# A change to a kernel

A Trainium2 kernel in Tile for eight cores. Each change is traced through the code before it is run; then its result is given, and at the end why.

## The inputs

From the reference program:

~~~python
D_MODEL = 1024
BATCH = 1
SEQ = 512
DEPTH = 1
HEAD_DIM = 64
ROPE_DIM = HEAD_DIM // 4
ROPE_THETA = 500000.0
DIFF_HEADS = 4
DIFF_V_DIM = 2 * HEAD_DIM
NSA_HEADS = 8
NSA_KV_HEADS = 2
NSA_GROUP = NSA_HEADS // NSA_KV_HEADS
N_BRANCH = 3
CMP_BLOCK = 32
CMP_STRIDE = 16
CMP_HIDDEN = 4 * HEAD_DIM
SEL_BLOCK = 64
SEL_TOP_N = 16
WINDOW = 512
D_FF = 2816
Q_BLOCK = 128
SEL_Q_CHUNK = 64
MIX_WIDTH = DIFF_HEADS * DIFF_V_DIM + NSA_HEADS * HEAD_DIM
IN_SIZES = (DIFF_HEADS * 2 * HEAD_DIM, DIFF_HEADS * 2 * HEAD_DIM, DIFF_HEADS * DIFF_V_DIM,
            NSA_HEADS * HEAD_DIM) + (NSA_KV_HEADS * HEAD_DIM,) * 6 + (NSA_HEADS * N_BRANCH,)
IN_WIDTH = sum(IN_SIZES)
EPS = 1e-6
NEG_INF = -1e30
FORCE_SCORE = 1e9
kernel_name = "hymba_diffattn_nsa_macaron_layer"
_drawn_inputs = setup_float32
def setup_float32(seed: int = 0) -> dict:
    key = jax.random.key(0)
    ks = jax.random.split(key, 26)
    f32 = jnp.float32
    L = DEPTH
    def w(k, shape, fan_in):
        return jax.random.normal(k, shape, f32) * fan_in ** -0.5
    def gain(k, n):
        return 1.0 + 0.1 * jax.random.normal(k, (L, n), f32)
    return {
        'x': jax.random.normal(ks[0], (BATCH, SEQ, D_MODEL), f32),
        'ff1_norm_pre': gain(ks[1], D_MODEL),
        'ff1_w_gate': w(ks[2], (L, D_MODEL, D_FF), D_MODEL),
        'ff1_w_up': w(ks[3], (L, D_MODEL, D_FF), D_MODEL),
        'ff1_w_down': w(ks[4], (L, D_FF, D_MODEL), D_FF),
        'ff1_norm_post': gain(ks[5], D_MODEL),
        'mix_norm_pre': gain(ks[6], D_MODEL),
        'w_in': w(ks[7], (L, D_MODEL, IN_WIDTH), D_MODEL),
        'lambda_q1': 0.1 * jax.random.normal(ks[8], (L, HEAD_DIM), f32),
        'lambda_k1': 0.1 * jax.random.normal(ks[9], (L, HEAD_DIM), f32),
        'lambda_q2': 0.1 * jax.random.normal(ks[10], (L, HEAD_DIM), f32),
        'lambda_k2': 0.1 * jax.random.normal(ks[11], (L, HEAD_DIM), f32),
        'diff_subln': gain(ks[12], DIFF_V_DIM),
        'cmp_pe_k': 0.1 * jax.random.normal(ks[13], (L, CMP_BLOCK, HEAD_DIM), f32),
        'cmp_k_w1': w(ks[14], (L, CMP_BLOCK * HEAD_DIM, CMP_HIDDEN), CMP_BLOCK * HEAD_DIM),
        'cmp_k_w2': w(ks[15], (L, CMP_HIDDEN, HEAD_DIM), CMP_HIDDEN),
        'cmp_pe_v': 0.1 * jax.random.normal(ks[16], (L, CMP_BLOCK, HEAD_DIM), f32),
        'cmp_v_w1': w(ks[17], (L, CMP_BLOCK * HEAD_DIM, CMP_HIDDEN), CMP_BLOCK * HEAD_DIM),
        'cmp_v_w2': w(ks[18], (L, CMP_HIDDEN, HEAD_DIM), CMP_HIDDEN),
        'w_out': w(ks[19], (L, MIX_WIDTH, D_MODEL), MIX_WIDTH),
        'mix_norm_post': gain(ks[20], D_MODEL),
        'ff2_norm_pre': gain(ks[21], D_MODEL),
        'ff2_w_gate': w(ks[22], (L, D_MODEL, D_FF), D_MODEL),
        'ff2_w_up': w(ks[23], (L, D_MODEL, D_FF), D_MODEL),
        'ff2_w_down': w(ks[24], (L, D_FF, D_MODEL), D_FF),
        'ff2_norm_post': gain(ks[25], D_MODEL),
    }
def setup_float32(seed=0):
    import zlib
    import numpy as np
    out = dict(_drawn_inputs(seed))
    spreads = {}
    factors = {'lambda_k1': 8.0, 'lambda_q2': 8.0, 'cmp_pe_k': 8.0}
    for name, (base, spread) in spreads.items():
        noise = np.random.default_rng([zlib.crc32(name.encode()), seed]).standard_normal(out[name].shape)
        drawn = base * np.exp(spread * noise) if base else spread * noise
        out[name] = jnp.asarray(drawn.astype(out[name].dtype))
    for name, factor in factors.items():
        out[name] = (out[name] * factor).astype(out[name].dtype)
    return out
def setup_inputs():
    return {k: jnp.asarray(v).astype(jnp.bfloat16) for k, v in setup_float32(0).items()}
~~~

## The kernel

This version passes the check below. Parts that the changes do not touch are left out, as marked.

~~~python
import math
import ml_dtypes
import numpy as np
import concourse.bass as bass
from concourse import mybir
BF = mybir.dt.bfloat16
F32 = mybir.dt.float32
ACT = mybir.ActivationFunctionType
ALU = mybir.AluOpType
AX = mybir.AxisListType
G = [list(range(8))]
NEG = -1e30
LAM_INIT = 0.8 - 0.6 * math.exp(-0.3 * 0)
SHARD4 = ("core_b", "hbm")
def input_shard_spec():
    return {
        "ff1_w_gate": (None, None, SHARD4),
        "ff1_w_up": (None, None, SHARD4),
        "ff1_w_down": (None, SHARD4, None),
        "ff2_w_gate": (None, None, SHARD4),
        "ff2_w_up": (None, None, SHARD4),
        "ff2_w_down": (None, SHARD4, None),
    }
def _consts():
    p = np.arange(128)
    tri_s = np.where(p[None, :] > p[:, None], NEG, 0.0)
    tri_t = np.where(p[:, None] > p[None, :], NEG, 0.0)
    perm = np.zeros((128, 128))
    for b in (0, 64):
        for i in range(8):
            perm[b + i + 8, b + i] = 1.0
            perm[b + i, b + i + 8] = 1.0
    pos = np.arange(512, dtype=np.float64)
    inv = 500000.0 ** (-np.arange(0, 16, 2, dtype=np.float64) / 16)
    ang = pos[None, :] * inv[:, None]
    c = np.ones((128, 512))
    s = np.zeros((128, 512))
    for b in (0, 64):
        c[b : b + 8] = np.cos(ang)
        c[b + 8 : b + 16] = np.cos(ang)
        s[b : b + 8] = -np.sin(ang)
        s[b + 8 : b + 16] = np.sin(ang)
    cm = np.zeros((128, 512))
    t = np.arange(512)
    for j in range(31):
        cm[j] = np.where(16 * j + 31 <= t, 0.0, NEG)
    cm[31] = np.where(t < 31, 0.0, NEG)
    cm[32:] = NEG
    big = np.concatenate([tri_s, tri_t, perm, c, s, cm], axis=1)
    return np.eye(128).astype(ml_dtypes.bfloat16), big.astype(ml_dtypes.bfloat16)
def kernel(tc, ins, outs):
    nc = tc.nc
    out = outs[0]
    sync, act, dve, pool, pe = nc.sync, nc.scalar, nc.vector, nc.gpsimd, nc.tensor
    ident_np, big_np = _consts()
    ident_d = nc.inline_tensor(ident_np, name="c_ident")
    big_d = nc.inline_tensor(big_np, name="c_big")
    with tc.sbuf_pool(name="sb", bufs=1) as sb, tc.psum_pool(name="ps", bufs=8) as pp:
        def T(shape, dt, name, tag=None, bufs=1):
            return sb.tile(shape, dt, name=name, tag=tag or name, bufs=bufs)
        p1cm = tc.sbuf_pool(name="p1", bufs=1)
        p1 = p1cm.__enter__()
        def T1(shape, dt, name):
            return p1.tile(shape, dt, name=name)
        def PS(name):
            return pp.tile([128, 512], F32, name=name, tag="ps")
        def after(ins_, dep, sync_=True):
            cls = mybir.DependencyClass.Sync if sync_ else mybir.DependencyClass.NoSync
            tc.add_manual_dep(
                ins_.ins, dep.ins.name, mybir.DependencyInfo(cls, mybir.DependencyReason.DATA), reason="order"
            )
        chain = []
        def load_late(dst, src, gate):
            d = sync.dma_start(out=dst, in_=src)
            after(d, gate)
            if len(chain) >= 3:
                after(d, chain[-3])
            chain.append(d)
        pid = sync.partition_id()
        half = pid // 4
        pidv = dve.partition_id()
        pidp = pe.partition_id()
        x = T1([128, 2, 1024], BF, "x")
        ident = T([128, 128], BF, "ident")
        xsrc = ins["x"][0]
        for t in range(2):
            sync.dma_start(out=x[:, t, :], in_=xsrc[bass.ds(half * 256 + t * 128, 128), :])
        act.dma_start(out=ident[:], in_=ident_d[:, :])
        gl0 = T([8, 128], BF, "gl0")
        act.dma_start(out=gl0[:], in_=ins["ff1_norm_pre"][0].rearrange("(k p) -> k p", p=128))
        CH = ((0, 256), (256, 384))
        def load_gu(pref, tile, last, dma, cb=None):
            for c0, n in CH:
                for j, nm in enumerate(("gate", "up")):
                    dma(
                        tile[:, :, j, c0 : c0 + n],
                        ins[f"{pref}_w_{nm}"][0].rearrange("(k p) f -> p k f", p=128)[:, :, c0 : c0 + n],
                    )
            for j, nm in enumerate(("gate", "up")):
                dma(
                    last[:, :, 64 * j : 64 * j + 64],
                    ins[f"{pref}_w_{nm}"][0].rearrange("(k p) f -> p k f", p=128)[:, :, 640:704],
                )
            if cb:
                cb()
        gu1 = T1([128, 8, 2, 640], BF, "gu1")
        gl1 = T1([128, 8, 128], BF, "gl1")
        gl = T([41, 128], BF, "gl")
        xo = T1([64, 1024], BF, "xo")
        def load_gl():
            for a in range(2):
                sync.dma_start(out=xo[32 * a : 32 * a + 32, :], in_=xsrc[bass.ds(pid * 32 + a * 256, 32), :])
        load_gu("ff1", gu1, gl1, lambda o_, i_: sync.dma_start(out=o_, in_=i_), load_gl)
        wd1 = T1([128, 6, 1024], BF, "wd1")
        w = ins["ff1_w_down"][0]
        sync.dma_start(out=wd1[:, 0:5, :], in_=w[0:640, :].rearrange("(i p) f -> p i f", p=128))
        sync.dma_start(out=wd1[64:128, 5, :], in_=w[640:704, :])
        big = T([128, 1920], BF, "big")
        tri_s, tri_t, perm = big[:, 0:128], big[:, 128:256], big[:, 256:384]
        ropec, ropes, cmask = big[:, 384:896], big[:, 896:1408], big[:, 1408:1920]
        wi = T([128, 8, 707], BF, "wi")
        hd = pid // 2
        wsrc = ins["w_in"][0].rearrange("(k p) f -> p k f", p=128)
        o = 0
        for off, n in (
            (1536 + pid * 64, 64),
            (pid * 64, 64),
            (512 + pid * 64, 64),
            (2048 + half * 64, 64),
            (2176 + half * 64, 64),
            (2304 + half * 64, 64),
            (2560 + half * 64, 64),
            (2432 + half * 64, 64),
            (2688 + half * 64, 64),
            (1024 + hd * 128, 128),
            (2816 + pid * 3, 3),
        ):
            sync.dma_start(out=wi[:, :, o : o + n], in_=wsrc[:, :, bass.ds(off, n)])
            o += n
        sync.dma_start(out=big[:], in_=big_d[:, :])
        w2 = T([128, 2, 2, 64], BF, "w2")
        per = T([32, 2, 64], BF, "per")
        for i, n in enumerate(("k", "v")):
            sync.dma_start(out=w2[:, i], in_=ins[f"cmp_{n}_w2"][0].rearrange("(h p) f -> p h f", p=128))
            sync.dma_start(out=per[:, i, :], in_=ins[f"cmp_pe_{n}"][0])
        lamv = T([128, 4, 64], BF, "lamv")
        for i, n in enumerate(("lambda_q1", "lambda_k1", "lambda_q2", "lambda_k2")):
            sync.dma_start(out=lamv[:, i, :], in_=ins[n][:, :].broadcast_to([128, 64]))
        w1 = T([128, 32, 256], BF, "w1")
        wo = T([128, 8, 1024], BF, "wo")
        def load_w1(i, h, gate):
            n = "kv"[i]
            load_late(
                w1[64 * i : 64 * i + 64, 16 * h : 16 * h + 16],
                ins[f"cmp_{n}_w1"][0][1024 * h : 1024 * h + 1024, :].rearrange("(q d) f -> d q f", d=64),
                gate,
            )
        dummy = T([128, 514], BF, "dummy")
        dve.memset(dummy[:], 0.0)
        def warm(n, gate, nm):
            p = PS(f"warm_{nm}")
            for i in range(n):
                d = dummy[:, bass.ds(pidp // 4, 512)] if nm == "a" and i == 0 else dummy[:, 0:512]
                mm = pe.matmul(p[:], lhsT=dummy[:, 0:128], rhs=d, start=(i == 0), stop=(i == n - 1))
                if i == 0 and gate is not None:
                    after(mm, gate)
        mhalf = T([128, 2], F32, "mhalf")
        pool.memset(mhalf[:], -0.5)
        eps = T([128, 1], F32, "eps")
        pool.memset(eps[:], 1e-6)
        gps = PS("gps")
        pe.matmul(gps[:, 0:8], lhsT=gl0[:], rhs=ident[0:8, 0:8], start=True, stop=True)
        warm(9, None, "s")
        gT0 = T([128, 8], F32, "gT0")
        dve.tensor_copy(gT0[:], gps[:, 0:8])
        ss = T([128, 2], F32, "ss")
        act.activation(eps[:], eps[:], ACT.Copy)
        junk = T1([128, 1024], BF, "junk")
        junk2 = T1([128, 1024], BF, "junk2")
        act.activation(junk[:], x[:, 0, :], ACT.Square, accum_out=ss[:, 0:1])
        ssb = T([128, 2], F32, "ssb")
        dve.scalar_tensor_tensor(
            junk2[:, 0:512], x[:, 1, 0:512], 1.0, x[:, 1, 0:512], op0=ALU.mult, op1=ALU.mult, accum_out=ssb[:, 0:1]
        )
        act.activation(junk2[:, 512:1024], x[:, 1, 512:1024], ACT.Square, accum_out=ssb[:, 1:2])
        dve.tensor_tensor(ss[:, 1:2], ssb[:, 0:1], ssb[:, 1:2], op=ALU.add)
        ms0 = T([128, 2], F32, "ms0")
        dve.tensor_scalar(ms0[:], ss[:], 1.0 / 1024, 1e-6, op0=ALU.mult, op1=ALU.add)
        r0 = T([128, 2], F32, "r0")
        r0op = pool.tensor_tensor(r0[:], ms0[:], mhalf[:], op=ALU.pow)
        ones = T([128, 128], BF, "ones")
        after(pool.memset(ones[:], 1.0), r0op, False)
        onesD = T([128, 128], BF, "onesD")
        after(pool.memset(onesD[:], 1.0 / 1024), r0op, False)
        onesV = T([128, 128], BF, "onesV")
        after(pool.memset(onesV[:], 1.0 / 128), r0op, False)
        dg0 = T1([128, 2, 128], BF, "dg0")
        for t in range(2):
            dve.tensor_scalar(dg0[:, t, :], ident[:], r0[:, t : t + 1], None, op0=ALU.mult)
        xT = T1([128, 8, 256], BF, "xT")
        for k2 in range(4):
            p = PS(f"xt{k2}")
            for kk in range(2):
                k = 2 * k2 + kk
                for t in range(2):
                    pe.matmul(
# ... lines 207 to 218 left out
        after(pool.dma_start(out=gl[40:41, :], in_=ins["diff_subln"][:, :]), r0op, False)
        def ffn(gu, gul, wd, rhs_of, pl, nm, mid, on_chunk, early=0):
            actT = pl.tile([128, 6, 256], BF, name=f"actT{nm}")
            sg = pl.tile([128, 6, 256], BF, name=f"sg{nm}")
# ... lines 223 to 263 left out
            def reduce_chunk(c):
                hp = PS(f"hps{nm}{c}")
                hv = hp[:, 0:128].rearrange("p (f a i) -> p f a i", f=2, a=2)
                gv = gots[c][:].rearrange("p (a j) f i -> p j a f i", a=2)
                for a in range(2):
                    for j in range(4):
                        mm = pe.matmul(hv[:, :, a, :], lhsT=ident[:], rhs=gv[:, j, a], start=(j == 0), stop=(j == 3))
                        if a == 0 and j == 0:
                            after(mm, dn_last[0], False)
                return on_chunk(c, hp, mm)
            for c in range(4):
                part = pl.tile([128, 8, 2, 32], BF, name=f"part{nm}{c}")
                got = pl.tile([128, 8, 2, 32], BF, name=f"got{nm}{c}")
                for kk in range(2):
# ... lines 278 to 296 left out
                    else:
                        dve.tensor_copy(dst, src)
                with tc.collective(replica_groups=G, shared_outs=[got[:]], sems=1, stream=f"rs{c}") as cc:
                    inc = cc.remote_dma_broadcast_einops(
                        got[:].rearrange("p r f i -> p r (f i)"),
                        part[:].rearrange("p r f i -> p r (f i)"),
                        remote_sem=cc.sems[0],
                        rearrange="R p s f -> s p R f",
                    )
                    cc.wait_inc(cc.sems[0], inc, acquire=[got[:]])
                gots.append(got)
            stats = [reduce_chunk(0), reduce_chunk(1)]
            stats[0]()
            stats.append(reduce_chunk(2))
            stats[1]()
            stats[2]()
            reduce_chunk(3)()
        class Norm:
            def __init__(self, nm, gain, g2, gx2, gnext, resid, xg):
                self.nm, self.gain, self.g2, self.gx2 = nm, gain, g2, gx2
                self.gnext, self.resid, self.xg = gnext, resid, xg
                self.q = T([128, 8, 2, 64], BF, f"q_{nm}", tag="nq")
                self.hg = T([128, 8, 64], BF, f"hg_{nm}", tag="hg")
                self.hgg = T([128, 8, 64], BF, f"hgg_{nm}", tag="hgg")
# ... lines 321 to 332 left out
                def stats():
                    for f in range(2 * c, 2 * c + 2):
                        pe.matmul(
                            self.st2[:, 0:64], lhsT=self.g2[:, f, :], rhs=q[:, f, 0], start=(f == 0), stop=(f == 7)
                        )
                        pe.matmul(
                            self.st[:, 0:128],
                            lhsT=onesD[:],
                            rhs=q[:, f].rearrange("p s i -> p (s i)"),
                            start=(f == 0),
                            stop=(f == 7),
                        )
                return stats
            def finish(self, sxx):
# ... lines 347 to 362 left out
                B = [T([128, 4, 64], F32, f"B_{nm}{h}", tag=f"nB{h}") for h in range(2)]
# ... lines 364 to 370 left out
                for h in range(2):
# ... lines 372 to 374 left out
                    after(yl, yp, False)
                    ev = T([128, 8, 256], BF, f"ev_{nm}{h}", tag=f"ev{h}")
                    with tc.collective(replica_groups=G, shared_outs=[ev[:]], sems=1, stream=f"ag{nm}{h}") as cc:
                        inc = cc.remote_dma_broadcast_einops(
                            ev[:],
                            yn[:].rearrange("p f i -> p (f i)"),
                            remote_sem=cc.sems[0],
                            repeat="R p f -> S p R f",
                        )
                        cc.wait_inc(cc.sems[0], inc, acquire=[ev[:]])
                    evs.append(ev[:].rearrange("p r (f a i) -> p f a r i", f=4, a=2))
                y = T([128, 8, 64], F32, f"y_{nm}")
                y_ = dve.tensor_tensor(y[:], self.hg[:], bc(r, 8), op=ALU.mult)
# ... lines 388 to 391 left out
        M = {}
# ... lines 393 to 410 left out
            def gain_bc(idx, fac, name):
                t = T([128, 8, 64], BF, name)
                op_ = dve.tensor_scalar(
                    t[:],
                    gTl[:, 8 * idx : 8 * idx + 8].unsqueeze(2).broadcast_to([128, 8, 64]),
                    fac,
                    None,
                    op0=ALU.mult,
                )
                if M.get("late"):
                    after(op_, M["late"], False)
                return t
            def gain_sq(idx, fac, name):
                col = T([128, 8], F32, f"{name}c")
                g = gTl[:, 8 * idx : 8 * idx + 8]
                op_ = dve.scalar_tensor_tensor(col[:], g, fac * fac / 1024, g, op0=ALU.mult, op1=ALU.mult)
                if M.get("late"):
                    after(op_, M["late"], False)
                t = T([128, 8, 128], BF, name)
                pool.tensor_copy(t[:], col[:].unsqueeze(2).broadcast_to([128, 8, 128]))
                return t
# ... lines 432 to 441 left out
        def sums1():
            xoT = M["xoT"]
            xsq = T1([128, 8, 64], BF, "xsq")
            act.activation(xsq[:], xoT[:], ACT.Square)
            sx = PS("sx")
            for k in range(8):
                pe.matmul(sx[:, 0:64], lhsT=onesD[:], rhs=xsq[:, k, :], start=(k == 0), stop=(k == 7))
            sxx = T([128, 64], F32, "sxx")
            dve.tensor_copy(sxx[:], sx[:, 0:64])
            M["sxx"] = sxx
# ... lines 452 to 454 left out
        def chunk1(c, hp, mm):
            if c == 0:
                for i, t_ in enumerate((ropec, ropes)):
                    M["rq"] = dve.tensor_copy(rq[:, i, :], t_[:, bass.ds(qt, 128)])
                sums1()
            M["rs_done"] = mm
            return M["na"].chunk(c, hp[:, 0:128])
# ... lines 462 to 472 left out
        def proj_part(p, c0, m, ks):
            for k in ks:
                mm = pe.matmul(
                    p[0:m, :].rearrange("p (a r i) -> p a r i", a=2, r=8),
                    lhsT=wi[:, k, c0 : c0 + m],
                    rhs=evs1[k // 4][:, k % 4],
                    start=(k == 0),
                    stop=(k == 7),
                )
                first.append(mm)
        def rope(p, rows, nm, dsts):
            a = T([128, 512], BF, f"ra_{nm}", tag="ra", bufs=2)
            act.copy(a[:], p[:])
            b = PS(f"rb_{nm}")
            pe.matmul(b[:], lhsT=perm, rhs=a[:], start=True, stop=True)
            u = T([128, 512], BF, f"ru_{nm}", tag="ru", bufs=2)
            dve.tensor_tensor(u[rows], a[rows], ropec[rows], op=ALU.mult)
            t = T([128, 512], BF, f"rt_{nm}", tag="rt", bufs=2)
            dve.tensor_tensor(t[rows], b[rows, :], ropes[rows], op=ALU.mult)
            for dst, r in dsts:
                dve.tensor_tensor(dst[r], u[r], t[r], op=ALU.add)
# ... lines 494 to 525 left out
        xq = p2.tile([128, 8, 128], BF, name="xq")
# ... lines 527 to 546 left out
        shp = p2.tile([128, 3, 128], BF, name="shp")
        ras = p2.tile([128, 128], BF, name="ras")
# ... lines 549 to 553 left out
        rus = p2.tile([128, 128], BF, name="rus")
        rts = p2.tile([128, 128], BF, name="rts")
# ... lines 556 to 565 left out
        evS = p2.tile([128, 8, 384], BF, name="evS")
        with tc.collective(replica_groups=G, shared_outs=[evS[:]], sems=1, stream="agS") as cc:
            inc = cc.remote_dma_broadcast_einops(
                evS[:], shp[:].rearrange("p f i -> p (f i)"), remote_sem=cc.sems[0], repeat="R p f -> S p R f"
            )
            cc.wait_inc(cc.sems[0], inc, acquire=[evS[:]])
        proj_part(pj1, 0, 128, range(4, 8))
        proj_part(pjk, 64, 128, range(8))
# ... lines 574 to 577 left out
        xg2 = p2.tile([128, 8, 64], F32, name="xg2")
        pool.tensor_tensor(xg2[:], x1[:], M["gf2"][:], op=ALU.mult)
        gx2b = p2.tile([128, 8, 64], F32, name="gx2b")
# ... lines 581 to 589 left out
        def s_phase(q, k, nm):
            negm = negms[nm] = T([128, 4], BF, f"nm_{nm}")
            for t in range(4):
                n = (t + 1) * 128
                p = PS(f"s_{nm}{t}")
                pe.matmul(p[:, 0:n], lhsT=q[:, t * 128 : n], rhs=k[:, 0:n], start=True, stop=False)
                pe.matmul(p[:, n - 128 : n], lhsT=ident[:], rhs=tri_s, start=False, stop=True)
                mx = dve.tensor_reduce(negm[:, t : t + 1], p[:, 0:n], axis=AX.X, op=ALU.max, negate=True)
                M["mx"] = mx
                if nm == "d":
                    after(mx, kvb, False)
        def max_row(q, row, nm):
            negm = negms[nm]
            p = PS(f"tr_{nm}")
            for t in range(4):
                pe.matmul(
                    p[:, t * 128 : t * 128 + 128],
                    lhsT=negm[:, t : t + 1].broadcast_to([128, 128]),
                    rhs=ident[:],
                    start=True,
                    stop=True,
                )
            act.copy(q[row : row + 1, :], p[row : row + 1, :])
        def st_phase(q, k, nm):
            pts = []
            for j in range(4):
# ... lines 616 to 624 left out
                act.activation(pt[:], p[:, 0:n], ACT.Exp, scale=0.125)
                pts.append(pt)
            return pts
        def pv_phase(pts, v_of, nv, nm):
            os_ = []
            per_bank = min(4, 512 // nv)
            for t in range(4):
                if t % per_bank == 0:
                    os_.append(PS(f"o_{nm}{t}"))
                c = (t % per_bank) * nv
                for j in range(t + 1):
# ... lines 636 to 644 left out
        def v_proj(t):
            p = PS(f"pv{t}")
            for k in range(8):
                pe.matmul(
                    p[:, 0:131],
                    lhsT=xn[:, k, t * 128 : t * 128 + 128],
                    rhs=wi[:, k, 576:707],
                    start=(k == 0),
                    stop=(k == 7),
                )
            act.copy(vall[:, t, 0:2, 0:64], p[:, 0:128].rearrange("p (s d) -> p s d", s=2))
            dve.tensor_scalar(gpre[:, t, :], p[:, 128:131], -44.0, None, op0=ALU.max)
# ... lines 657 to 667 left out
        gu2 = p2.tile([128, 8, 2, 640], BF, name="gu2")
        gl2 = p2.tile([128, 8, 128], BF, name="gl2")
        wd2 = p2.tile([128, 6, 1024], BF, name="wd2")
        parts = []
        load_gu("ff2", gu2, gl2, lambda o_, i_: parts.append((o_, i_)))
        for o_, i_ in parts[0:1]:
            load_late(o_, i_, kvb)
# ... lines 675 to 744 left out
        def a2a(src, st):
            dst = T([128, 8, 64], BF, f"r{st}")
            with tc.collective(replica_groups=G, shared_outs=[dst[:]], sems=1, stream=f"a2a{st}") as cc:
                inc = cc.remote_dma_broadcast_einops(
                    dst[:], src[:].rearrange("p s a i -> p s (a i)"), remote_sem=cc.sems[0], rearrange="R p s f -> s p R f"
                )
                cc.wait_inc(cc.sems[0], inc, acquire=[dst[:]])
            return dst
        sD = T([128, 8, 2, 32], BF, "sD")
        dve.tensor_copy(sD[:].rearrange("p s a i -> p a s i"), odp[:].rearrange("p (a s i) -> p a s i", a=2, s=8))
        rD = a2a(sD, "d")
        cp = PS("cp")
        for h in range(2):
            pe.matmul(cp[0:64, 0:31], lhsT=w2[:, 0, h, :], rhs=hg[:, h, :], start=(h == 0), stop=(h == 1))
        cp2 = PS("cp2")
        for h in range(2):
            pe.matmul(cp2[0:31, 0:64], lhsT=hg[:, 2 + h, :], rhs=w2[:, 1, h, :], start=(h == 0), stop=(h == 1))
        after(dve.tensor_copy(kcT[0:64, 0:31], cp[0:64, 0:31]), odv, False)
        dve.tensor_copy(vcx[0:31, 0:64], cp2[0:31, 0:64])
        gates = T([128, 4, 3], F32, "gates")
        act.activation(gates[:], gpre[:], ACT.Exp, scale=-1.0)
        act.activation(gates[:], gates[:], ACT.Ln, bias=1.0)
        act.activation(gates[:], gates[:], ACT.Exp, scale=-1.0)
        sc = PS("sc")
        for t in range(4):
            ts = slice(t * 128, t * 128 + 128)
            pe.matmul(sc[:, t * 32 : t * 32 + 32], lhsT=qn[:, ts], rhs=kcT[:, 0:32], start=True, stop=False)
            pe.matmul(sc[:, t * 32 : t * 32 + 32], lhsT=cmask[:, ts], rhs=ident[:, 0:32], start=False, stop=True)
        scv = sc[:, 0:128].rearrange("p (t c) -> p t c", t=4)
        negc = T([128, 4], F32, "negc")
        dve.tensor_reduce(negc[:], scv, axis=AX.X, op=ALU.max, negate=True)
        scs = T([128, 4, 32], F32, "scs")
        dve.tensor_tensor(scs[:], scv, negc[:].unsqueeze(2).broadcast_to([128, 4, 32]), op=ALU.add)
        act.activation(pc[:, :, 0:32], scs[:], ACT.Exp, scale=0.125)
        pts_w = st_phase(qw, kW, "w")
        stc = PS("stc")
        for t in range(4):
            pe.matmul(stc[:, t * 128 : t * 128 + 128], lhsT=pc[:, t, :], rhs=ident[:], start=True, stop=True)
        ptc = T([128, 512], BF, "ptc")
        act.copy(ptc[:], stc[:])
        osel = pv_phase(pts_s, lambda j: vall[:, j, 2, :], 65, "s")
        obs = []
        obl = [None]
        def branch(op_, b):
            ov = op_[:, 0:260].rearrange("p (t d) -> p t d", t=4)
            wt = T([128, 4], F32, f"wt{b}")
            rc = dve.reciprocal(wt[:], ov[:, :, 64])
            if b == 0:
                after(rc, sqDi, False)
            dve.tensor_tensor(wt[:], wt[:], gates[:, :, b], op=ALU.mult)
            ob = T([128, 4, 64], BF, f"ob{b}")
            if b == 1:
                for t in range(4):
                    act.activation(ob[:, t], ov[:, t, 0:64], ACT.Copy, scale=wt[:, t : t + 1])
            else:
                obl[0] = dve.tensor_tensor(ob[:], ov[:, :, 0:64], wt[:].unsqueeze(2).broadcast_to([128, 4, 64]), op=ALU.mult)
            obs.append(ob)
        branch(osel[0], 1)
        owin = pv_phase(pts_w, lambda j: vall[:, j, 3, :], 65, "w")
        lp = T([128, 2, 64], F32, "lp")
        lv = lamv[:].rearrange("p (b c) d -> p b c d", b=2)
        lop = dve.tensor_tensor(lp[:], lv[:, :, 0, :], lv[:, :, 1, :], op=ALU.mult)
        after(lop, M["late"], False)
        ls = T([128, 2], F32, "ls")
        dve.tensor_reduce(ls[:], lp[:], axis=AX.X, op=ALU.add)
        act.activation(ls[:], ls[:], ACT.Exp)
        nlam = T([128, 1], F32, "nlam")
        dve.tensor_tensor(nlam[:], ls[:, 1:2], ls[:, 0:1], op=ALU.subtract)
        dve.tensor_scalar(nlam[:], nlam[:], -LAM_INIT, None, op0=ALU.add)
        gsub = T([128, 1], F32, "gsub")
        lop = dve.tensor_scalar(gsub[:], gT[:, 40:41], 1.0 - LAM_INIT, None, op0=ALU.mult)
        after(lop, M["late"], False)
        rDv = rD[:].rearrange("p (h m) i -> p h m i", m=2)
        oD = T([128, 4, 64], F32, "oD")
        oDi = dve.scalar_tensor_tensor(oD[:], rDv[:, :, 1], nlam[:], rDv[:, :, 0], op0=ALU.mult, op1=ALU.add)
        load_late(*parts[1], oDi)
        load_late(*parts[2], oDi)
        sqD = T([128, 256], BF, "sqD")
        oDf = oD[:].rearrange("p h i -> p (h i)")
        sqDi = dve.tensor_tensor(sqD[:], oDf, oDf, op=ALU.mult)
        dps = PS("dps")
        dpsi = pe.matmul(dps[:, 0:256], lhsT=onesV[:], rhs=sqD[:], start=True, stop=True)
        oc = PS("oc")
        for t in range(4):
            pe.matmul(
                oc[:, t * 65 : t * 65 + 65], lhsT=ptc[:, t * 128 : t * 128 + 128], rhs=vcx[:], start=True, stop=True
            )
        branch(oc, 0)
        ob01 = T([128, 4, 64], BF, "ob01")
        dve.tensor_tensor(ob01[:], obs[0][:], obs[1][:], op=ALU.add)
        branch(owin[0], 2)
        M["obl"] = obl[0]
        rd = T([128, 256], F32, "rd")
        act.activation(rd[:], dps[:, 0:256], ACT.Ln, bias=eps[:])
        act.activation(rd[:], rd[:], ACT.Exp, scale=-0.5)
        oDn = T([128, 4, 64], BF, "oDn")
        oDni = dve.scalar_tensor_tensor(
            oDn[:].rearrange("p h i -> p (h i)"),
            oD[:].rearrange("p h i -> p (h i)"),
            gsub[:],
            rd[:],
            op0=ALU.mult,
            op1=ALU.mult,
        )
        after(oDni, M["obl"], False)
        onp = [PS("onp0"), PS("onp1")]
        for t in range(4):
            for b, ob in enumerate((ob01, obs[2])):
                for u in range(2):
                    pe.matmul(
                        onp[t // 2][64 * u : 64 * u + 64, (t % 2) * 128 : (t % 2) * 128 + 128],
                        lhsT=ob[:, t, :],
                        rhs=ident[:],
                        start=(b == 0),
                        stop=(b == 1),
                    )
        sN = T([128, 8, 2, 32], BF, "sN")
        act.copy(sN[:, :, 0], onp[0][:, 0:256].rearrange("p (s i) -> p s i", s=8))
        dve.tensor_copy(sN[:, :, 1], onp[1][:, 0:256].rearrange("p (s i) -> p s i", s=8))
        rN = a2a(sN, "n")
        hps2 = [PS(f"hps2_{c}") for c in range(4)]
        for ft in range(8):
            for hh in range(4):
                pe.matmul(
                    hps2[ft // 2][:, (ft % 2) * 64 : (ft % 2) * 64 + 64],
                    lhsT=wo[:, hh, ft * 128 : ft * 128 + 128],
                    rhs=oDn[:, hh, :],
                    start=(hh == 0 and ft % 2 == 0),
                    stop=False,
                )
        rNp = T([128, 4, 64], BF, "rNp")
        rNv = rN[:].rearrange("p (h b) i -> p h b i", b=2)
        for b in range(2):
            rNc = dve.tensor_copy(rNp[64 * b : 64 * b + 64], rNv[64 * b : 64 * b + 64, :, b])
        for o_, i_ in parts[3:]:
            load_late(o_, i_, rNc)
        stats = []
        nb = Norm("b", M["gp2"], g2b, gx2b, M["gf2"], x1, xg2)
        for ft in range(8):
            for hh in range(4):
                pe.matmul(
                    hps2[ft // 2][:, (ft % 2) * 64 : (ft % 2) * 64 + 64],
                    lhsT=wo[:, 4 + hh, ft * 128 : ft * 128 + 128],
                    rhs=rNp[:, hh, :],
                    start=False,
                    stop=(hh == 3 and ft % 2 == 1),
                )
            if ft % 2:
                stats.append(nb.chunk(ft // 2, hps2[ft // 2][:, 0:128]))
                if ft > 3:
                    stats[ft // 2 - 2]()
        stats[2]()
        stats[3]()
        x2, m2, evs2 = nb.finish(m1)
        x2h = T([128, 8, 64], BF, "x2h")
        x2l = T([128, 8, 64], BF, "x2l")
        dve.tensor_copy(x2h[:], x2[:])
        dve.tensor_tensor(x2l[:], x2[:], x2h[:], op=ALU.subtract)
        x2t = T([128, 512], F32, "x2t")
        def mid2():
            p = PS("x2p")
            for ft in range(8):
                hf = ft // 4
                for i, t in enumerate((x2h, x2l)):
                    pe.matmul(
                        p[64 * hf : 64 * hf + 64, (ft % 4) * 128 : (ft % 4) * 128 + 128],
                        lhsT=t[:, ft, :],
                        rhs=ident[:],
                        start=(i == 0),
                        stop=(i == 1),
                    )
            dve.tensor_copy(x2t[:], p[:])
        sq3 = T([128, 8, 64], BF, "sq3")
        hg3 = T([128, 8, 64], BF, "hg3")
        def chunk3(c, hp, mm):
            if c == 0:
                M["fin"] = PS("fin")
                M["fst"] = PS("fst")
            fin, fst = M["fin"], M["fst"]
            cs = slice(2 * c, 2 * c + 2)
            h = hp[:, 0:128].rearrange("p (f i) -> p f i", f=2)
            dve.tensor_tensor(hg3[:, cs], h, M["gp3"][:, cs], op=ALU.mult)
            act.activation(sq3[:, cs], h, ACT.Square)
            def stats():
                for ft in range(2 * c, 2 * c + 2):
                    hf = ft // 4
                    pe.matmul(
                        fin[64 * hf : 64 * hf + 64, (ft % 4) * 128 : (ft % 4) * 128 + 128],
                        lhsT=hg3[:, ft, :],
                        rhs=ident[:],
                        start=True,
                        stop=True,
                    )
                for ft in range(2 * c, 2 * c + 2):
                    for u in range(2):
                        pe.matmul(
                            fst[64 * u : 64 * u + 64, 0:1],
                            lhsT=sq3[:, ft, :],
                            rhs=onesD[:, 0:1],
                            start=(ft == 0),
                            stop=(ft == 7),
                        )
            return stats
        ffn(gu2, gl2, wd2, lambda k: evs2[k // 4][:, k % 4, bass.ds(pidp // 4, 1)].squeeze(1), p2, "B", mid2, chunk3, early=3)
        lnf = T([128, 1], F32, "lnf")
        act.activation(lnf[:], M["fst"][:, 0:1], ACT.Ln, bias=eps[:])
        rf = T([128, 1], F32, "rf")
        act.activation(rf[:], lnf[:], ACT.Exp, scale=-0.5)
        ov = out[0].rearrange("(a r i) f -> a i r f", a=2, r=8)
        for q in range(2):
            qs = slice(256 * q, 256 * q + 256)
            fo = T([128, 256], BF, f"fo{q}")
            dve.scalar_tensor_tensor(fo[:], M["fin"][:, qs], rf[:], x2t[:, qs], op0=ALU.mult, op1=ALU.add)
            allf = T([128, 8, 256], BF, f"allf{q}", tag=f"ev{q}")
            with tc.collective(replica_groups=G, shared_outs=[allf[:]], sems=1, stream=f"fin{q}") as cc:
                inc = cc.remote_dma_broadcast_einops(allf[:], fo[:], remote_sem=cc.sems[0], repeat="R p f -> S p R f")
                cc.wait_inc(cc.sems[0], inc, acquire=[allf[:]])
            for hf in range(2):
                for a in range(2):
                    sync.dma_start(
                        out=ov[a][:, :, hf * 512 + 256 * q : hf * 512 + 256 * q + 256],
                        in_=allf[64 * hf + 32 * a : 64 * hf + 32 * a + 32],
                    )
        p2cm.__exit__(None, None, None)
~~~

## The check

Each version is built for the chip and then run in the instruction-level simulator with its race detector on. The run must end, and the outputs must be finite and agree with the reference within bounds. A version can fail by a data race, a semaphore race, a deadlock, NaN or inf, wrong values, a read of memory that it has not written, or a refusal by the build. The simulator fills memory that was never written with NaN and refuses most reads of bytes that still belong to an earlier tile. Tile gives a tile its slot at its first write; tiles of one tag take their slots in the order in which the code first writes them, while other ready work may be reordered; a deadlock over slots is found when the kernel is built. The race detector takes semaphore waits and drains, with what follows from them, as order. Queue order serves between TensorE's matmuls and transposes, except in the row-tile case below; on another engine it does not order a compute instruction's write after an earlier compute instruction's read, whatever the distance. It also counts as data races, when nothing orders them, two engines on one PSUM bank and 32-partition quadrant, reads included; two matmuls from different row tiles of one tiling mode into one bank and quadrant; and two Pool instructions in which different Q7 cores both read or both write the same 16 partitions, the cores being counted from each operand's start partition. A wait on an engine's compute instruction covers its earlier compute instructions. Most reads of SBUF or PSUM bytes last written under another tensor's name are refused, padding included.

## Change 1, to the kernel above

~~~diff
--- before.py
+++ after.py
@@ -3,6 +3,7 @@
 import numpy as np
 import concourse.bass as bass
 from concourse import mybir
+from concourse.libnrt import PhysicalAddress, get_dma_mask_from_physical, logical_to_physical_core_id
 BF = mybir.dt.bfloat16
 F32 = mybir.dt.float32
 ACT = mybir.ActivationFunctionType
@@ -951,18 +952,44 @@
         rf = T([128, 1], F32, "rf")
         act.activation(rf[:], lnf[:], ACT.Exp, scale=-0.5)
         ov = out[0].rearrange("(a r i) f -> a i r f", a=2, r=8)
+        fos, allfs = [], []
         for q in range(2):
             qs = slice(256 * q, 256 * q + 256)
             fo = T([128, 256], BF, f"fo{q}")
             dve.scalar_tensor_tensor(fo[:], M["fin"][:, qs], rf[:], x2t[:, qs], op0=ALU.mult, op1=ALU.add)
-            allf = T([128, 8, 256], BF, f"allf{q}", tag=f"ev{q}")
-            with tc.collective(replica_groups=G, shared_outs=[allf[:]], sems=1, stream=f"fin{q}") as cc:
-                inc = cc.remote_dma_broadcast_einops(allf[:], fo[:], remote_sem=cc.sems[0], repeat="R p f -> S p R f")
-                cc.wait_inc(cc.sems[0], inc, acquire=[allf[:]])
-            for hf in range(2):
-                for a in range(2):
-                    sync.dma_start(
-                        out=ov[a][:, :, hf * 512 + 256 * q : hf * 512 + 256 * q + 256],
-                        in_=allf[64 * hf + 32 * a : 64 * hf + 32 * a + 32],
-                    )
+            fos.append(fo)
+            allfs.append(T([128, 8, 256], BF, f"allf{q}", tag=f"ev{q}"))
+        with tc.collective(replica_groups=G, shared_outs=[t[:] for t in allfs], sems=2, stream="fin") as cc:
+            for arm in tc.SwitchCoreId([mybir.EngineType.Pool, mybir.EngineType.SP], n=256):
+                me = arm.logical % 8
+                root = logical_to_physical_core_id(arm.logical - me, arm.node_id_4)
+                pa = PhysicalAddress.from_phys(root, node_id=arm.pa.node_id)
+                mask = get_dma_mask_from_physical(arm.pa.phys, root)
+                for q in range(2):
+                    cc.remote_dma(
+                        allfs[q][:, me, :],
+                        fos[q][:],
+                        remote_sem=cc.sems[q],
+                        pid=pa.pnc,
+                        routing_id=pa.rid,
+                        dma_engine_mask=mask,
+                    )
+                if me == 0:
+                    inc = sum(
+                        bin(
+                            get_dma_mask_from_physical(
+                                logical_to_physical_core_id(arm.logical + r, arm.node_id_4), root
+                            )
+                        ).count("1")
+                        for r in range(8)
+                    )
+                    for q in range(2):
+                        cc.wait_inc(cc.sems[q], inc, acquire=[allfs[q][:]])
+                    for q in range(2):
+                        for hf in range(2):
+                            for a in range(2):
+                                sync.dma_start(
+                                    out=ov[a][:, :, hf * 512 + 256 * q : hf * 512 + 256 * q + 256],
+                                    in_=allfs[q][64 * hf + 32 * a : 64 * hf + 32 * a + 32],
+                                )
         p2cm.__exit__(None, None, None)
~~~

### Trace

1. The diff, hunk by hunk.
- Import: adds `PhysicalAddress`, `get_dma_mask_from_physical` and `logical_to_physical_core_id`.
- Final loop: both `fo{q}` are computed first. `allf{q}` keeps shape [128, 8, 256] and tag `ev{q}`.
- Collective: streams `fin0` and `fin1`, one semaphore each, become one stream `fin` with two. The broadcast becomes a `remote_dma` from each core into slot `me` of the root.
- Wait: `cc.wait_inc` runs only where `me == 0`.
- Output: the eight `sync.dma_start` stores move under `me == 0`, inside the switch and the collective.

2. Shapes. The source `fos[q][:]` is [128, 256]. The destination `allfs[q][:, me, :]` drops the middle axis and is [128, 256]. Both are bf16 in SBUF, so nothing is cast and PSUM is not touched by the DMA. For me = 0 the destination covers elements 0..255 of each partition, for me = 3 elements 768..1023, and for me = 7 elements 1792..2047. The eight pieces fill 2048 elements, or 4096 bytes, exactly once. Partitions come from dim 0 alone, as the Trainium skill's SBUF page requires. No two senders overlap.

3. Does the layout match the old broadcast? The old `repeat="R p f -> S p R f"` put sender R's tile at [p, R, f] on every receiver. The new form puts sender `me` at [p, me, f] on the root. `ov` is `a i r f`, and each store pairs [32, 8, 256] of `ov[a]` with partitions `64 * hf + 32 * a` onward. For hf=0, a=0, q=0 that is partitions 0..31 and columns 0..255. For hf=1, a=1, q=1 it is partitions 96..127 and columns 768..1023. The indices match the removed lines, so placement is unchanged on the root.

4. Root selection. With arms for logical 0..255, `me = arm.logical % 8`. Logical 0 gives me 0 and root logical 0; logical 5 gives me 5 and root 0; logical 255 gives me 7 and root 248. In an eight-core run the root is logical 0, within `G = [list(range(8))]`. `pa.pnc` and `pa.rid` belong to that root. The `node_id_4` used for the sender's arm also names the root's node, which holds the same group of eight.

5. Semaphore count. Could the wait pass early, or never? Each sender's `dma_engine_mask` is `get_dma_mask_from_physical(arm.pa.phys, root)`. The root's `inc` sums the popcounts of masks computed for `arm.logical + r`, r = 0..7, against the same `root`. That is the same function over the same eight senders, the root's own copy included. If each named engine posts one increment, which fits the skill's DMA account of a +1 per participating engine after its data, the wait equals the total. An earlier pass would need a surplus, and none is issued. Sharing across the two q is avoided because `cc.sems[0]` and `cc.sems[1]` are separate. Whether the builder's remote DMA counts exactly one per mask bit is not in the printed lines.

6. Slots. `allf0` and `allf1` take the slots of `ev_b0` and `ev_b1`, each with bufs=1. Could a remote write land while the root still reads `ev_b{h}`? Those tiles are read by the second `ffn` through `evs2`. Both new tiles are in `shared_outs`, as each was in its own collective before, so their readiness is still announced through the collective. Also `M["fin"]` depends on all chunks of that ffn, and `fo` depends on `fin`. First-write order for each tag is still ev_1, ev_b, allf. No slot is requested in the opposite order, so no cycle forms.

7. Both `fo` tiles before the collective. `fo0` and `fo1` have their own tags and their own bytes, each [128, 256] bf16. `dve.scalar_tensor_tensor` reads one PSUM tensor, `M["fin"]`, plus `rf` and `x2t` from SBUF, as before, so the one-PSUM-input rule holds. The remote DMAs read `fos[q]`, whose writer is that DVE instruction, under the same name. Sending q=0 after `fo1` costs overlap only.

8. The stores inside the switch. Does `sync.dma_start` wait for the remote data? The SBUF reads are of `allfs[q]`, and both `cc.wait_inc(..., acquire=[allfs[q][:]])` calls stand ahead of all eight stores in the same arm. SP, which issues the stores, and Pool are both listed in `tc.SwitchCoreId`, so SP enters the arm. The acquire names the bytes the stores read, and Tile forms the dependency from that access. The printed lines do not show the collective to be a hand-synchronised section. The order rests on that acquire.

9. Cores 1 to 7. There the arm sends two tiles and does nothing more. Nobody sends to them on `cc.sems`, and they do not wait, so no hang arises. `allf{q}` is never read there, so no unwritten SBUF is read. Their `out`, however, is never written; before, each core stored the whole result. Is that a fault? If the check compares each core's own `out`, seven hold unwritten memory, which the simulator fills with NaN. If the result is taken from the first core, or `out` is one tensor, the root's eight stores cover it: 2 halves × 2 column blocks × 2 row groups give 512 rows × 1024 columns. The printed check says only "the outputs"; it does not name the cores. The question stays open.

10. Removed waits. On cores 1 to 7 the two `wait_inc` calls went together with their only readers, the stores, so no access lost its guard. On the root both pairs remain. No later collective follows, and `p2cm.__exit__` releases only p2, while `fos` and `allfs` live in `sb`.

11. Weighing. Layout, counts, slots and waits close. Two risks remain: seven cores leave `out` unwritten, which would show as NaN if every core's copy is checked, and stores under a per-core arm depend on builder handling that is not printed. The riskiest new access is the root's SP read of `allfs[q]`, closed by `cc.wait_inc(cc.sems[q], inc, acquire=[allfs[q][:]])`. The root's result is complete, so a pass is the likelier forecast, with NaN on the other cores as the main alternative.

Verdict before the run: it passes the check (chance of passing: 57 in 100).

### Result

The version passed the check.

## Why change 1 passed

A near version read memory that it had not written, or went out of bounds:

~~~text
concourse.bass_interp.WorkerFailure: Worker process crashed during simulation: 2 (exit code 1), 3 (exit code 1), 4 (exit code 1), 5 (exit code 1), 6 (exit code 1), 7 (exit code 1), 8 (exit code 1)
Worker 2 raised RuntimeError: Attempt to read data for sbuf tensor allf0_1713 (id: 186) accessed memory that's potentially conflicting with
- ev_b0_1394 (line 61, id: 164)
(The other workers' errors are in this exception's `raised`, and on stderr.)
~~~

From that version to this one:

~~~diff
--- before.py
+++ after.py
@@ -961,5 +961,5 @@
             allfs.append(T([128, 8, 256], BF, f"allf{q}", tag=f"ev{q}"))
         with tc.collective(replica_groups=G, shared_outs=[t[:] for t in allfs], sems=2, stream="fin") as cc:
-            for arm in tc.SwitchCoreId([mybir.EngineType.Pool], n=256):
+            for arm in tc.SwitchCoreId([mybir.EngineType.Pool, mybir.EngineType.SP], n=256):
                 me = arm.logical % 8
                 root = logical_to_physical_core_id(arm.logical - me, arm.node_id_4)
@@ -986,10 +986,10 @@
                     for q in range(2):
                         cc.wait_inc(cc.sems[q], inc, acquire=[allfs[q][:]])
-        for q in range(2):
-            for hf in range(2):
-                for a in range(2):
-                    sync.dma_start(
-                        out=ov[a][:, :, hf * 512 + 256 * q : hf * 512 + 256 * q + 256],
-                        in_=allfs[q][64 * hf + 32 * a : 64 * hf + 32 * a + 32],
-                    )
+                    for q in range(2):
+                        for hf in range(2):
+                            for a in range(2):
+                                sync.dma_start(
+                                    out=ov[a][:, :, hf * 512 + 256 * q : hf * 512 + 256 * q + 256],
+                                    in_=allfs[q][64 * hf + 32 * a : 64 * hf + 32 * a + 32],
+                                )
         p2cm.__exit__(None, None, None)
~~~

The place that could most easily have broken is the set of eight `sync.dma_start` stores, which now read `allfs[q]`, a buffer that is filled on core 0 alone. Remote data reaches a root alone: every sender writes `allfs[q][:, me, :]` on `root`, so on cores 1 to 7 nothing ever writes `allf0` or `allf1`. Those tiles use tags `ev0` and `ev1`, whose bytes were last written under the names `ev_b0` and `ev_b1`.

The line that keeps it right is `if me == 0:`, with the stores inside it and `EngineType.SP` added to `tc.SwitchCoreId` so that SP, which issues them, takes the arm. In the near version the stores stood after the switch and every core ran them. Workers 2 to 8 crashed; worker 2's message names a read of `allf0` conflicting with `ev_b0`. Seven failing workers match the seven cores that receive nothing. The deciding rule, refusing bytes last written under another tensor's name, comes from the check and the message.

On the root, `cc.wait_inc` by itself executes nothing; the stores wait because they read the buffers in `acquire=`, inside the arm that announces the count. The old broadcast filled `allf{q}` on every core, which protected the same stores there.

On a chip. No chip run of this version is shown, and a pass in the simulator leaves that open.

The trace in hindsight. The forecast was right. Step 9 decided it: on cores 1 to 7 "`allf{q}` is never read there, so no unwritten SBUF is read". The near version's crash confirms that this was the real risk. Step 8 is right about the acquire ordering the stores.

Step 6 is unsupported in "First-write order for each tag is still ev_1, ev_b, allf": no printed name is `ev_1`; the printed tiles on the tag are `ev_{nm}{h}` and then `allf{q}`, and the first Norm's name is not printed.

The pass settles step 9's doubt, since unwritten `out` on seven cores did not fail the check, and step 5's, since the mask-bit count was met. Step 11 named the root's read as riskiest, whereas the near version failed on the reads of the other cores, which `if me == 0:` removes. Step 5 rested on a guess about the builder. Step 9's "they do not wait" is incomplete: every announced count is waited for at the end of the kernel, and cores 1 to 7 do not hang there because the join of the switch pads their arms up to the root's total.

To carry over. When a broadcast becomes a send to one root, check that every read of the receive buffer is confined to the root's arm, with the reading engine listed in the switch, because the other cores still hold the earlier tile's bytes.
